# A change to a kernel

A Trainium2 kernel in raw Bass. Each change is traced through the code before it is run; then its result is given, and at the end why.

## The inputs

From the reference program:

~~~python
D_MODEL = 1024
BATCH = 1
SEQ = 256
DEPTH = 2
GRID_W = 64
CTX_LEN = 256
HEAD_DIM = 64
ROPE_THETA = 10000.0
Q_BLOCK = 128
EPS = 1e-6
B_WIDTH = D_MODEL // 4
B_GROUPS = 4
B_GROUP_DIM = B_WIDTH // B_GROUPS
POOL_WINDOWS = (2, 4, 8, 16)
A_WIDTH = D_MODEL - B_WIDTH
A_Q_HEADS = A_WIDTH // HEAD_DIM
A_KV_HEADS = A_Q_HEADS // 3
A_GROUP = A_Q_HEADS // A_KV_HEADS
A_KV_WIDTH = A_KV_HEADS * HEAD_DIM
A_IN_WIDTH = A_WIDTH + 2 * A_KV_WIDTH + B_WIDTH
D_CH = D_MODEL // 4
C_QK_DIM = HEAD_DIM
C_V_DIM = 2 * HEAD_DIM
C_WIDTH = D_MODEL - D_CH
C_HEADS = C_WIDTH // C_V_DIM
CONV_WIDTH = 31
C_IN_WIDTH = 3 * C_WIDTH + 2 * D_CH
FFN_HIDDEN = -(-8 * D_MODEL // (3 * 256)) * 256
ALPHA = (2.0 * DEPTH) ** 0.25
BETA = (8.0 * DEPTH) ** -0.25
F32 = jnp.float32
N_MEM = 256
N_MIXERS = 2
D_MIX = D_MODEL
ML_HEADS = 4
ML_HEAD_DIM = 192
ML_WIDTH = ML_HEADS * ML_HEAD_DIM
ML_CHUNK = 64
RG_WIDTH = 768
RG_BLOCKS = 8
RG_BLOCK_DIM = RG_WIDTH // RG_BLOCKS
RG_CONV = 4
RG_C = 8.0
def setup_inputs(seed=0):
    out = dict(first_inputs(seed))
    for name, value in second_inputs(seed + 1).items():
        if name != "x":
            out[name + "_2"] = value
    return out
def setup_inputs(seed=0):
    import zlib
    import numpy as np
    out = dict(_drawn_inputs(seed))
    spreads = {}
    factors = {'ab_q_gain': 8.0,
     'ab_k_gain': 8.0,
     'ab_pool_scale': 8.0,
     'cd_lambda_q1': 4.581,
     'cd_lambda_k1': 8.0,
     'cd_lambda_q2': 8.0,
     'cd_lambda_k2': 8.0,
     'cd_subln_gain': 8.0,
     'cd_conv_b': 8.0,
     'cd_conv_ln_g': 8.0,
     'cd_conv_ln_b': 8.0,
     'ada_b': 4.349,
     'mlstm_norm_g_2': 8.0,
     'rglru_conv_b_2': 7.358,
     'rglru_b_a_2': 22.698,
     'rglru_b_x_2': 8.0,
     'ln1_b_2': 3.363,
     'peer_w_q_2': 7.512,
     'peer_subkeys_2': 7.503,
     'peer_u_2': 8.0,
     'peer_v_2': 7.542,
     'ln2_b_2': 3.558}
    for name, (base, spread) in spreads.items():
        noise = np.random.default_rng([zlib.crc32(name.encode()), seed]).standard_normal(out[name].shape)
        drawn = base * np.exp(spread * noise) if base else spread * noise
        out[name] = __import__('jax').numpy.asarray(drawn.astype(out[name].dtype))
    for name, factor in factors.items():
        out[name] = (out[name] * factor).astype(out[name].dtype)
    return out
~~~

## The kernel

This version passes the check below. Parts that the changes do not touch are left out, as marked.

~~~python
import math
from contextlib import ExitStack
import numpy as np
import concourse.bass as bass
from concourse import mybir
ALU = mybir.AluOpType
ACT = mybir.ActivationFunctionType
F32 = mybir.dt.float32
F32R = mybir.dt.float32r
BF16 = mybir.dt.bfloat16
U32 = mybir.dt.uint32
AX_X = mybir.AxisListType.X
P = 128
D = 1024
T = 256
KD = D // P
DEPTH = 2
HD = 64
FFN = 2816
FH = FFN // P
# ... lines 21 to 33 left out
PH = 8
KEYS = 128
# ... lines 36 to 38 left out
R = 6
SPLIT = 3
QUARTER = D // 4
PHASES = 3
CTX, LAT = 0, 1
Q_ORDER = [0, 3, 1, 4, 2, 5, 6, 9, 7, 10, 8, 11]
def const_layout():
    at, off = {}, 0
# ... lines 47 to 49 left out
        at[name] = (off, off + n)
# ... lines 51 to 53 left out
    at, off = {}, 0
# ... lines 55 to 61 left out
        at[name] = (off, off + n)
        off += n
    return at, off
def stage_list():
    s = [("lambda", "va")]
    for l in range(2):
        s += [("ada0", "pav")] if l == 0 else []
        s += [("modulate0", "av")] if l == 0 else []
# ... lines 70 to 77 stand in the diff
        s += [(f"attend{l}", "pav"), (f"out{l}{LAT}", "pavg")]
    return s
# ... lines 80 to 99 left out
ROPE = {0: [(j, T) for j in range(8)], 1: [(j, 0) for j in range(6)] + [(j, T) for j in range(6, 12)]}
def project_tiles(l):
    return [(first + m, t0, nt, form) for first, n, t0, nt, form, _ in PROJECT[l] for m in range(n)]
QUERIES = 2 * PH
# ... lines 104 to 112 stand in the diff
        blocks.append((f"project{l}", tensor, 1, n))
        for _ in range(ADA_AFTER[l][n]):
# ... lines 115 to 133 left out
    return weight_blocks(tensor) + (QUERIES if tensor.startswith("peer") else 0)
def weight_blocks(tensor):
    return TILES[tensor.rstrip("01")]
def first_block(stage):
    total = 0
    for name, tensor, n, *_ in WEIGHTS:
        if name == stage:
            return total
        total += blocks_of(tensor, n)
    raise KeyError(stage)
# ... lines 144 to 149 left out
def after_output(stage, t, unit):
    return t * (unit + 1) + (first_block(stage) + 3 * unit + 1)
def split_before(stage):
    total = 0
    for name, tensor, n, *_ in WEIGHTS:
        if name == stage:
# ... lines 156 to 162 stand in the diff
        self.eng, self.sem, self.n = eng, sem, 0
    def __call__(self, ins):
# ... lines 165 to 169 left out
        self.at = 0
    def steps(self, eng, n, unit, step, phases=2):
        per = math.lcm(R // math.gcd(R, unit), phases)
        if self.at == 0 and n > per:
            self.steps(eng, per, unit, step, phases)
            self.steps(eng, n - per, unit, lambda i, par, b: step(i + per, par, b), phases)
            return
        turns = n // per
        if turns < 2:
            turns = 0
        base = self.at
        def blocks(k, it):
            out = []
            for b in range(unit):
                s = base + k * unit + b
                out.append((s % R, s // R + it * (per * unit // R), s + it * (per * unit), s % SPLIT))
            return out
        if turns:
            with eng.Fori(0, turns) as it:
                for k in range(per):
                    step(it * per + k, k % phases, blocks(k, it))
        for i in range(turns * per, n):
            step(i, i % phases, blocks(i, 0))
        self.at += n * unit
def program(nc, a, out, spread_rows):
    ctx = ExitStack()
    with ctx:
        def sb(name, shape, dt=F32):
            return ctx.enter_context(nc.sbuf_tensor(name, shape, dt))
        def sem(name):
            return ctx.enter_context(nc.semaphore(name))
        C_AT, C_N = const_layout()
        Q_AT, Q_N = param_layout()
        ring = sb("ring", [P, R, D])
# ... lines 204 to 217 left out
        x_split = sb("x_split", [P, 2, KD, T], F32R)
        h_split = sb("h_split", [P, PHASES, 2, T], F32R)
        ps = ctx.enter_context(nc.psum_tensor("ps", [P, 8, 512], F32))
# ... lines 221 to 223 left out
        def const(name, rows=P, lo_row=0):
            lo, hi = C_AT[name]
            return consts[lo_row:lo_row + rows, lo:hi]
        def param(name, i=0, rows=P, n=1):
            lo = Q_AT[name][0] + i
# ... lines 229 to 293 left out
        block_used = sem("block_used")
# ... lines 295 to 307 left out
        w_high, w_low = sem("weights_high"), sem("weights_low")
# ... lines 309 to 331 left out
        coef_made, coef_high, coef_ready, gelu_made = (sem(n) for n in (
# ... lines 333 to 342 left out
        def rg_sum(g):
            bank = (0, 1, 2, 3, 6, 7, 0, 1)[g // 2]
            return ps[0:RB, bank, (g % 2) * T:(g % 2 + 1) * T]
        def enter(eng, name):
            for e in "pavg":
                n = stages_of(e, name)
                if n:
                    eng.wait_ge(stage[e], n)
# ... lines 351 to 386 left out
        def out_tiles(l, n):
            lo = n * T if l == 0 else 0
            if l < 3:
                return [(mixed[:, k, lo:lo + T], P) for k in range(KD)]
            return [(mixed[:, k, 0:T], P) for k in (8, 9)] + [(mixed[0:RB, k, 0:T], RB) for k in range(NRB)]
# ... lines 392 to 399 left out
        def _(sp):
# ... lines 401 to 404 left out
            def fetch(t, i, blk):
                slot, _, seq, _ = blk
                src = t[i, :, :] if isinstance(i, int) else t[bass.ds(i, 1), :, :].rearrange("o p n -> (o p) n")
                if not isinstance(seq, int) or seq >= R:
                    sp.wait_ge(block_used, seq - (R - 1))
                sp.dma_start(ring[0:t.shape[1], slot, 0:t.shape[2]], src).then_inc(filled[slot], 16)
# ... lines 411 to 424 left out
            def stream_peer(l):
# ... lines 426 to 433 left out
                def routed_rows(j):
                    if j % READ == 4 and j // READ + 1 < -(-KEYS // READ):
                        sp.wait_ge(coef_made, KEYS * l + j - 4 + 1)
# ... lines 437 to 457 left out
        def _(pool):
# ... lines 459 to 527 left out
            for e in "pav":
                pool.wait_ge(stage[e], stages_of(e, f"out3{LAT}") + 1)
            pool.dma_start(out, x[:, LAT, :, :]).then_inc(stored, 16)
            pool.wait_ge(stored, 16)
        @block.tensor
        def _(pe):
            place = RingPlace()
            n_out = [0, 0]
            n_unit, n_ln, n_hid, n_mean, n_back, n_split, n_tile = [0], [0], [0], [0], [0], [0], [0]
            mm = nc.tensor.matmul
            def leave():
                pe.drain().then_inc(stage["p"], 1)
            def wait_filled(blk):
                slot, turn, _, _ = blk
                pe.wait_ge(filled[slot], (turn + 1) * 16)
            def ada_block(l, n, k, blk):
# ... lines 544 to 548 left out
                last.then_inc(block_used, 1)
# ... lines 550 to 556 left out
            def ada(l):
# ... lines 558 to 569 left out
                def one(n, par, b):
                    for k in range(KD):
# ... lines 572 to 575 left out
                        last.then_inc(block_used, 1)
# ... lines 577 to 583 left out
            def project(src, runs, fresh=False):
                for run, (_, n, t0, nt, form, width) in enumerate(runs):
                    def one(m, par, b):
# ... lines 587 to 605 left out
                        last.then_inc(block_used, 1)
# ... lines 607 to 619 left out
            def project_early(l):
                if l == 0:
                    enter(pe, "project0")
                tiles = project_tiles(l)
                out0, rope0 = len(project_tiles(0)) * l, len(ROPE[0]) * l
                def product(n, b):
                    _, t0, nt, form = tiles[n]
                    wait_filled(b)
                    if n >= 2:
                        pe.wait_ge(early_out, out0 + n - 1)
# ... lines 630 to 641 left out
                    last.then_inc(block_used, 1)
# ... lines 643 to 648 left out
                def partner(i):
# ... lines 650 to 652 left out
                    else:
                        pe.wait_ge(early_out, out0 + GLU + i + 1)
# ... lines 655 to 746 left out
            def passes(dst, w, at, rhs, first, final, shared=False):
                for i, (wp, rp) in enumerate(((0, 0), (0, 1), (1, 0))):
# ... lines 749 to 756 stand in the diff
                    if i == 0:
                        wait_filled(b[0])
                    else:
                        pe.wait_ge(w_low, base + i)
# ... lines 761 to 775 stand in the diff
                              start=(k == 0), stop=(k == KD - 1))
                last.then_inc(ln_var, 1)
                n_ln[0] += 1
            def token_rows(ph, b, first, final):
                for r in range(2):
                    for c in range(2):
                        for i, (hp, wp) in enumerate(((0, 0), (0, 1), (1, 0))):
                            last = mm(ps[:, 2 * r + c, :], h_split[:, ph, hp, r * P:(r + 1) * P],
                                      w_split[:, b[3], wp, c * 512:(c + 1) * 512],
                                      start=(first and i == 0), stop=(final and i == 2),
                                      skip_group_check=True)
                        if final and (r, c) != (1, 1):
                            last.then_inc(bank_ready, 1)
# ... lines 789 to 795 stand in the diff
                        split_ready(k)
                        for j, b in enumerate(blks):
                            if k == 0:
                                pe.wait_ge(w_low, b[2] + (w_base + 1))
                            last = passes(ps[:, 4, j * T:(j + 1) * T], b[3], k * P, [x_split[:, i, k, :] for i in range(2)],
                                          k == 0 and j == 0, k == KD - 1, shared=True)
                            if k == KD - 1:
                                last.then_inc(block_used, 1)
                    n_split[0] += 1
                def go_in(t, ph, blks):
                    if not isinstance(t, int) or t >= PHASES:
                        pe.wait_ge(hid_ready, t + (base - 2))
                    for j, b in enumerate(blks):
                        pe.wait_ge(w_low, b[2] + (w_base + 1))
                        for k in range(KD):
                            last = passes(ps[:, 4 + ph, j * T:(j + 1) * T], b[3], k * P,
                                          [x_split[:, i, k, :] for i in range(2)], k == 0, k == KD - 1)
                        last.then_inc(block_used, 1)
                def go_out(t, ph, b, first=False, final=False):
                    pe.wait_ge(hid_ready, t + (base + 1))
                    pe.wait_ge(w_low, b[2] + (w_base + 1))
# ... lines 817 to 820 left out
                place.steps(pe, 1, unit, lambda _, ph, b: go_in_first(b))
                place.steps(pe, 1, unit, lambda _, ph, b: go_in(1, 1, b))
                place.steps(pe, 1, unit + 1, lambda i, ph, b: both(0, 0, b, first=True))
                place.steps(pe, n - 3, unit + 1, lambda i, ph, b: both(i + 1, (ph + 1) % PHASES, b), PHASES)
                for t in (n - 2, n - 1):
# ... lines 826 to 833 stand in the diff
                    for r in range(2):
                        last = nc.tensor.transpose(wide[:, m, r * P:(r + 1) * P], by_token[:, r, m * P:(m + 1) * P],
# ... lines 836 to 923 left out
            def peer(l):
                name = f"hidden{l}"
                pe.wait_ge(subk_loaded, 16 * (l - 1))
                lb = l - 2
                base, first, w_base = 2 * PH * lb, first_block(name), split_before(name)
                def query(m, b):
# ... lines 930 to 935 left out
                    last.then_inc(block_used, 1)
                def score(m):
                    pe.wait_ge(q_kept, base + m + 1)
                    if m >= 4:
                        pe.wait_ge(k_best, PH * lb + m // 2 - 1)
# ... lines 941 to 944 left out
                def go_in(u, bank, blk, split):
                    if not isinstance(u, int) or u >= 2:
                        pe.wait_ge(gelu_made, u + (KEYS * lb - 1))
                    pe.wait_ge(w_low, split)
                    for k in range(KD):
# ... lines 950 to 958 stand in the diff
                    for half in range(2):
                        bank = 2 * (s % 2) + half
                        if s >= 2:
                            pe.wait_ge(g_kept, 2 * U_SPREAD * lb + 2 * (s - 2) + half + 1)
# ... lines 963 to 967 left out
                def turn_picks():
                    pe.wait_ge(k_pick, l - 1)
                    for t in range(2):
                        for i in range(3):
                            last = mm(single[:, t, i * P:(i + 1) * P], picks[:, i, t, :], const("ident"),
# ... lines 973 to 998 stand in the diff
                        turn_picks()
                    if 0 <= u - (QUERIES + U_PICK) < U_SPREAD:
                        spread(u - (QUERIES + U_PICK))
                    early_input(u)
# ... lines 1003 to 1009 stand in the diff
                place.steps(pe, 1, 1, lambda _, par, b: go_out(KEYS - 1, (KEYS - 1) % PHASES, b[0], final=True))
                turn_back(by_token_at[False])
                norm(name)
                leave()
            ada(0)
            for l in range(2):
                project_early(l)
                attend(l)
                if l == 0:
# ... lines 1019 to 1027 stand in the diff
                    project(x[:, LAT, :, :], PROJECT[2])
                else:
                    project(x[:, LAT, :, :], PROJECT[3][0:2], fresh=True)
                    rglru_gates(True)
                    project(x[:, LAT, :, :], PROJECT[3][2:3])
# ... lines 1033 to 1063 left out
        def _(act):
# ... lines 1065 to 1067 left out
            def leave():
                act.drain().then_inc(stage["a"], 1)
            def project(name, runs, at, done):
                done += first_block(name)
                for first, n, _, nt, _, width in runs:
                    def one(i):
                        for par in range(2):
                            act.wait_ge(block_used, 2 * i + (done + par + 1))
                            lo = at + (first + par) * 512
# ... lines 1077 to 1122 left out
            def project_early(l):
                enter(act, f"project{l}")
                for n, (j, _, nt, _) in enumerate(project_tiles(l)):
                    act.wait_ge(block_used, product_block(l, n) + 1)
# ... lines 1127 to 1156 left out
            def keep_ada(l, n, done):
                act.wait_ge(block_used, done)
# ... lines 1159 to 1161 left out
            def heads_squares(name, tiles):
                enter(act, name)
                for i in range(len(tiles) + 1):
                    if i < len(tiles):
# ... lines 1166 to 1168 left out
                        f(work[:, (i % 2) * 512:(i % 2) * 512 + n], tiles[i], ACT.Square).then_inc(squared, 1)
# ... lines 1170 to 1177 left out
            def attend(l):
# ... lines 1179 to 1217 left out
                heads(n - 1)
                n_unit[0] += n
# ... lines 1220 to 1232 stand in the diff
                    act.wait_ge(ln_scaled, KD * n_ln[0] + k + 1)
                    if follow != "shift":
                        shifted(s, ln, k12, k)
                    if follow == "shift":
                        f(x_split[:, 0, k, :], h2[:, k, :], ACT.Identity, bias=cols[:, 104 + k:105 + k]).then_inc(x_high, 1)
                    elif follow == "split":
                        f(x_split[:, 0, k, :], res[:, k, :], ACT.Identity, bias=param(f"ln{ln}b{k12}", k)).then_inc(x_high, 1)
                n_ln[0] += 1
            def high_of(b, lag, rows=P):
                slot, turn, seq, w = b
# ... lines 1243 to 1251 stand in the diff
            def first_highs(name):
                place.at = first_block(name)
# ... lines 1254 to 1259 stand in the diff
                base = n_hid[0]
                def high(b):
                    high_of(b, SPLIT - 1)
                def later(lo, hi):
                    for k in range(lo, hi):
                        act.wait_ge(ln_later, KD * n_later[0] + k + 1)
                        shifted(s, l, 1, k)
                    if (l, s) == (0, LAT):
                        modulate(1, lo, hi)
                    n_later[0] += hi == KD
                def one(t, ph):
                    act.wait_ge(block_used, after_input(name, t, unit))
                    if not isinstance(t, int) or t >= PHASES:
                        act.wait_ge(hid_ready, t + (base - 2))
                    f(gate[:, ph, :], ps[:, 4 + ph, T:2 * T], ACT.Silu).then_inc(gate_ready, 1)
# ... lines 1275 to 1282 stand in the diff
                        act.wait_ge(bank_ready, 3 * n_back[0] + i + 1)
                    else:
                        act.wait_ge(block_used, first_block(name) + blocks_in(name))
                    f(by_token[:, i // 2, (i % 2) * 512:(i % 2 + 1) * 512], ps[:, i, :], ACT.Copy).then_inc(rows_kept, 1)
                n_back[0] += 1
            def peer(l):
                name = f"hidden{l}"
                lb = l - 2
                first, w_base = first_block(name), split_before(name)
                high = high_of
                def gelu(u, at, bank, used):
                    act.wait_ge(block_used, used)
                    if not isinstance(u, int) or u >= AHEAD:
                        act.wait_ge(coef_made, u + (KEYS * lb + 1 - AHEAD))
                    dst = early[:, at, :] if isinstance(at, int) else \
                        early[:, bass.ds(at, 1), :].rearrange("p o t -> p (o t)")
                    f(dst, ps[:, 4 + bank, 0:T], ACT.Gelu).then_inc(gelu_made, 1)
                def early_gelu(u):
                    gelu(u, u, u % 2, first + (2 * u + 2 if u < QUERIES else u + QUERIES + 1))
                def spread_kept(s):
                    for half in range(2):
                        n = 2 * U_SPREAD * lb + 2 * s + half
                        act.wait_ge(g_ready, n + 1)
                        if s % 2 == 0 and half == 0 and s >= 4:
                            act.wait_ge(g_stored[s // 2 % 2], 16 * (T // WRITE // 2 * lb + s // 4))
# ... lines 1308 to 1310 left out
                    if s % 2:
                        act.wait_ge(g_kept, 2 * U_SPREAD * lb + 2 * s + 2)
                        act.dma_start(spread_rows[lb][:, s // 2, :, :], staged[:, s // 2 % 2, :, :])\
                            .then_inc(g_stored[s // 2 % 2], 16)
                for m in range(QUERIES):
                    act.wait_ge(block_used, first + 2 * m + 1)
                    if m >= 4:
                        act.wait_ge(k_score, 2 * PH * lb + m - 3)
# ... lines 1319 to 1321 left out
                for u in range(QUERIES, AHEAD - 2):
# ... lines 1323 to 1328 left out
                    if u == QUERIES + U_PICK - 2:
                        for t in range(2):
                            act.wait_ge(k_turn, 2 * lb + t + 1)
# ... lines 1332 to 1356 left out
            for l in range(2):
# ... lines 1358 to 1362 left out
                if l == 0:
                    enter(act, "modulate0")
                    modulate(0)
                    leave()
                project_early(l)
                attend(l)
# ... lines 1369 to 1376 stand in the diff
                enter(act, f"project{l}")
# ... lines 1378 to 1386 left out
                if l == 2:
# ... lines 1388 to 1407 left out
                    leave()
# ... lines 1409 to 1415 stand in the diff
            chain = Chain(dve, chain_v)
            place = RingPlace()
            n_unit, n_ln, n_follow, n_hid, n_sq, n_root, n_back, n_tile = [0], [0], [0], [0], [0], [0], [0], [0]
            v = nc.vector
            def leave():
                dve.drain().then_inc(stage["v"], 1)
# ... lines 1422 to 1444 left out
            def project_early(l):
# ... lines 1446 to 1465 left out
                else:
                    conv_taps(2 * len(ROPE[1]), CONV)
                    dve.wait_ge(conv_p, 1)
                    v.tensor_tensor(conved, conved, over(ps[:, 2, 0:T], 2), ALU.subtract).then_inc(conv_v, 1)
# ... lines 1470 to 1533 left out
            def biased(l, n):
# ... lines 1535 to 1542 left out
                if n in (1, 4):
                    dve.wait_ge(ada_out, 6 * l + n + 1)
                    v.tensor_scalar(mod[:, l, n * KD:(n + 1) * KD, :], mod[:, l, n * KD:(n + 1) * KD, :], 1.0, None,
# ... lines 1546 to 1552 stand in the diff
                    complete(name, k)
                    v.scalar_tensor_tensor(res[:, k, :], wide[:, k, :], mod[:, l, part_ * KD + k, j:j + 1],
                                           res[:, k, :], ALU.mult, ALU.add).then_inc(res_ready, 1)
            def complete(name, k):
                if name.startswith("hidden"):
# ... lines 1558 to 1561 left out
                else:
                    dve.wait_ge(block_used, first_block(name) + blocks_in(name))
# ... lines 1564 to 1568 left out
            def norm(name, s, ln, k12, follow=None, prepare=None):
                gain, shift = param(f"ln{ln}g{k12}", n=KD), param(f"ln{ln}b{k12}", n=KD)
                dve.wait_ge(ln_mean, n_ln[0] + 1)
                for q in range(4):
                    two = res[:, 2 * q:2 * q + 2, :]
                    v.tensor_tensor(two, two, over(pair[:, 0, 0:T], 2), ALU.subtract).then_inc(ln_centred, 1)
                if prepare:
                    prepare()
                if follow == "shift":
                    j = 1 if s == CTX else 0
                    scale2, shift2 = mod[:, ln, 4 * KD:5 * KD, j], mod[:, ln, 3 * KD:4 * KD, j]
                    v.tensor_tensor(cols[:, 96:96 + KD], gain, scale2, ALU.mult)
                    chain(v.tensor_tensor(cols[:, 104:104 + KD], shift, scale2, ALU.mult))
                    chain(v.tensor_tensor(cols[:, 104:104 + KD], cols[:, 104:104 + KD], shift2, ALU.add))
                    gain, shift = cols[:, 96:96 + KD], cols[:, 104:104 + KD]
                inverse_root(work[:, 4096:4096 + T])
                dve.wait_ge(ln_centred, 4 * (n_ln[0] + 1))
                scaled = h2 if follow == "shift" else res
                def low(k):
                    dve.wait_ge(x_high, KD * n_follow[0] + k + 1)
                    v.scalar_tensor_tensor(x_split[:, 1, k, :], scaled[:, k, :], shift[:, k:k + 1],
                                           x_split[:, 0, k, :].bitcast(F32), ALU.add, ALU.subtract).then_inc(x_low, 1)
                for k in range(KD):
                    v.scalar_tensor_tensor(scaled[:, k, :], res[:, k, :], gain[:, k:k + 1],
                                           work[:, 4096:4096 + T], ALU.mult, ALU.mult).then_inc(ln_scaled, 1)
                    if follow and k:
                        low(k - 1)
                if follow:
# ... lines 1597 to 1621 stand in the diff
                v.tensor_tensor(w_split[0:rows, w, 1, :], ring[0:rows, slot, :], w_split[0:rows, w, 0, :].bitcast(F32),
                                ALU.subtract).then_inc(w_low, 1)
            def hidden(name, n, unit, l):
                base, w_base = n_hid[0], split_before(name) - first_block(name)
                def low(b):
                    low_of(b, b[2] + (w_base + 1))
                def later(lo, hi):
                    for k in range(lo, hi):
                        v.scalar_tensor_tensor(res[:, k, :], res[:, k, :], param(f"ln{l}g1", k),
                                               work[:, 4096:4096 + T], ALU.mult, ALU.mult).then_inc(ln_later, 1)
                def one(t, ph):
                    dve.wait_ge(gate_ready, t + (base + 1))
                    swiglu(t, ph).then_inc(hid_made, 1)
                    dve.wait_ge(hid_made, t + (base + 1))
                    if not isinstance(t, int) or t >= PHASES:
                        dve.wait_ge(block_used, after_output(name, t - PHASES, unit))
                    v.tensor_copy(h_split[:, ph, 0, :], hid[:, ph, :]).then_inc(hid_high, 1)
                    dve.wait_ge(hid_high, t + (base + 1))
                    v.tensor_tensor(h_split[:, ph, 1, :], hid[:, ph, :], h_split[:, ph, 0, :].bitcast(F32),
                                    ALU.subtract).then_inc(hid_ready, 1)
                hidden_steps(dve, place, name, n, unit, low, one, later)
                n_hid[0] += n
# ... lines 1644 to 1785 left out
            def peer(l):
                name = f"hidden{l}"
                lb = l - 2
                base, first, w_base = PH * lb, first_block(name), split_before(name)
                low = low_of
# ... lines 1791 to 1847 left out
                by_head = top_w.rearrange("p t (h k) -> p h t k", h=PH)
                dve.wait_ge(k_place, base + PH)
# ... lines 1850 to 1856 stand in the diff
                chain(v.reciprocal(top_sum, top_sum))
                v.tensor_tensor(picks[:, 2].rearrange("p t (h k) -> p t h k", h=PH), w,
                                top_sum.unsqueeze(3).to_broadcast([P, 2, PH, TOPK]), ALU.mult)
# ... lines 1860 to 1870 stand in the diff
                    if s >= 2:
                        dve.wait_ge(g_ready, 2 * (n - 1))
                    v.tensor_tensor(hot_j[:, b], places, over(keys[:, 1, at], KEYS), ALU.is_equal).then_inc(hot_j_made, 1)
                    v.tensor_tensor(hot_i[:, b], over(key_row, GROUP),
                                    keys[:, 0, at].unsqueeze(2).to_broadcast([P, GROUP, KEYS]), ALU.is_equal)
# ... lines 1876 to 1884 left out
                def weighed(j, blk, lag):
                    if j % READ == 0:
                        g = j // READ
                        dve.wait_ge(g_read[g % 2], 16 * ((6, 5)[g % 2] * lb + g // 2 + 1))
                    dve.wait_ge(gelu_made, j + (KEYS * lb + 1))
# ... lines 1890 to 1893 left out
                    dve.wait_ge(coef_made, j + (KEYS * lb + 1))
                    dve.wait_ge(block_used, blk[2] - lag)
                    v.tensor_copy(h_split[:, ph, 0, :], coef[:, ph, :]).then_inc(coef_high, 1)
                    dve.wait_ge(coef_high, j + (KEYS * lb + 1))
                    v.tensor_tensor(h_split[:, ph, 1, :], coef[:, ph, :], h_split[:, ph, 0, :].bitcast(F32),
                                    ALU.subtract).then_inc(coef_ready, 1)
# ... lines 1900 to 1909 stand in the diff
                for j in range(PAIRS, KEYS):
                    place.steps(dve, 1, 1, lambda _, par, b: tail(j, b[0]))
                plain_sum(name)
                norm(name, LAT, l, 2)
# ... lines 1914 to 1938 left out
            def rows(n):
                dve.wait_ge(block_used, first_block("ada0") + (n + 1) * KD)
# ... lines 1941 to 1958 left out
            for l in range(2):
# ... lines 1960 to 1967 left out
                else:
# ... lines 1969 to 1984 stand in the diff
                    mlstm()
# ... lines 1986 to 1988 left out
                attend(l)
# ... lines 1990 to 1996 stand in the diff
    c = np.zeros((P, n), np.float32)
    def put(name, value):
        lo, hi = at[name]
        c[:value.shape[0], lo:hi] = value.reshape(value.shape[0], -1)
# ... lines 2001 to 2022 left out
    for g, w in enumerate(WINDOWS):
        lo, hi = np.clip(pos - w // 2, 0, T), np.clip(pos + (w - 1 - w // 2) + 1, 0, T)
# ... lines 2025 to 2050 left out
def lay_out(i):
    a = {}
    a["consts"] = constants()
    at, n = param_layout()
    prm = np.zeros((P, n), np.float32)
    def put(name, value):
        lo, hi = at[name]
# ... lines 2058 to 2069 left out
    for g in range(4):
        lo = (g % 2) * 64
# ... lines 2072 to 2138 left out
~~~

## The check

Each version is built for the chip and then run in the instruction-level simulator with its race detector on. The run must end, and the outputs must be finite and agree with the reference within bounds. A version can fail by a data race, a semaphore race, a deadlock, NaN or inf, wrong values, a read of memory that it has not written, or a refusal by the build. The simulator fills memory that was never written with NaN and refuses most reads of bytes that still belong to an earlier tile.

## Change 1, to the kernel above

~~~diff
--- before.py
+++ after.py
@@ -70,8 +70,7 @@
         s += [(f"project{l}", "pav")]
         s += [(f"attend{l}", "pavg" if l == 0 else "pav")]
         s += [("pool", "pv")] if l == 0 else [("subln", "pav")]
-        for n in ((CTX, LAT) if l == 0 else (LAT,)):
-            s += [(f"out{l}{n}", "pav")]
+        s += [(f"out{l}{CTX if l == 0 else LAT}", "pav")]
     for l in (2, 3):
         s += [(f"project{l}", "pav")]
         s += [("mlstm", "pavg"), ("mlstm_norm", "pav")] if l == 2 else []
@@ -104,9 +103,12 @@
 AHEAD = 60
 U_PICK, U_SPREAD = 8, 32
 EARLY = 2 * QUERIES + (AHEAD - QUERIES)
+PLAIN = [u for u in range(AHEAD) if u < 1 or QUERIES <= u < QUERIES + U_PICK or QUERIES + U_PICK <= u < QUERIES + U_PICK + U_SPREAD and u % 3 == 0]
 PAIRS = KEYS - AHEAD
 TILES = {"ffn": 3 * FH, "peer": 2 * KEYS}
 READ, WRITE = 12, 16
+def splits_to(u):
+    return u - sum(p < u for p in PLAIN)
 def project_weights(l, tensor, n_products):
     blocks, at = [], ADA_FIRST[l]
     for n in range(n_products):
@@ -156,7 +158,7 @@
             return total
         if name.startswith("out"):
             total += n - (tensor != "rg_out_r")
-        total += 0 if n else weight_blocks(tensor)
+        total += 0 if n else weight_blocks(tensor) - (len(PLAIN) if tensor.startswith("peer") else 0)
     raise KeyError(stage)
 class Chain:
     def __init__(self, eng, sem):
@@ -749,8 +751,10 @@
                     last = mm(dst, w_split[:, w, wp, at:at + P], rhs[rp], start=(first and i == 0),
                               stop=(final and i == 2), skip_group_check=shared)
                 return last
-            def out_project(name, tiles):
-                enter(pe, name)
+            def out_project(name, tiles, lo=0, hi=None):
+                hi = len(tiles) if hi is None else hi
+                if lo == 0 and name != f"out0{LAT}":
+                    enter(pe, name)
                 base = split_before(name)
                 def one(i, par, b):
                     rhs, rows = tiles[i]
@@ -761,15 +765,18 @@
                         pe.wait_ge(tile_low, n_tile[0] + i)
                     last = accumulate(i, rhs, b[0], rows, i == len(tiles) - 1)
                     last.then_inc(block_used, 1)
-                for i in range(len(tiles)):
+                for i in range(lo, hi):
                     place.steps(pe, 1, 1, lambda _, par, b: one(i, par, b))
-                n_tile[0] += len(tiles) - 1
-                norm(name)
-            def norm(name):
+                if hi == len(tiles):
+                    n_tile[0] += len(tiles) - 1
+                    norm(name)
+            def norm(name, between=None):
                 for k in range(KD):
                     pe.wait_ge(res_ready, KD * n_ln[0] + k + 1)
                     last = mm(pair[:, 0, 0:T], const("mean_d"), res[:, k, :], start=(k == 0), stop=(k == KD - 1))
                 last.then_inc(ln_mean, 1)
+                if between:
+                    between()
                 for k in range(KD):
                     pe.wait_ge(ln_squared, 4 * n_ln[0] + k // 2 + 1)
                     last = mm(pair[:, 1, 0:T], const("mean_d"), work[:, k * T:(k + 1) * T],
@@ -789,7 +796,7 @@
                 last.then_inc(block_used, 1)
             def split_ready(k):
                 pe.wait_ge(x_low, KD * n_split[0] + k + 1)
-            def hidden(name, n, unit):
+            def hidden(name, n, unit, between=None):
                 base, w_base = n_hid[0], split_before(name) - first_block(name)
                 def go_in_first(blks):
                     for k in range(KD):
@@ -826,8 +833,9 @@
                     place.steps(pe, 1, 1, lambda _, ph, b, t=t: go_out(t, t % PHASES, b[0], final=(t == n - 1)))
                 n_hid[0] += n
                 turn_back(by_token_at[True])
-                norm(name)
-                leave()
+                norm(name, between)
+                if between is None:
+                    leave()
             def turn_back(by_token):
                 pe.wait_ge(rows_kept, 4 * (n_back[0] + 1))
                 for m in range(KD):
@@ -950,9 +958,22 @@
                         last = passes(ps[:, 4 + bank, 0:T], blk[3], k * P, [x_split[:, i, k, :] for i in range(2)],
                                       k == 0, k == KD - 1)
                     last.then_inc(block_used, 1)
+                def plain_in(u, blk):
+                    wait_filled(blk)
+                    if u >= 2:
+                        pe.wait_ge(gelu_made, u + (KEYS * lb - 1))
+                    for k in range(KD):
+                        last = mm(ps[:, 4 + u % 2, 0:T], ring[:, blk[0], k * P:(k + 1) * P], x[:, LAT, k, :],
+                                  start=(k == 0), stop=(k == KD - 1))
+                    last.then_inc(block_used, 1)
+                def early_in(u, blk):
+                    if u in PLAIN:
+                        plain_in(u, blk)
+                    else:
+                        go_in(u, u % 2, blk, w_base + splits_to(u) + 1)
                 def go_out(j, ph, blk, opens=False, final=False):
                     pe.wait_ge(coef_ready, j + (KEYS * lb + 1))
-                    pe.wait_ge(w_low, blk[2] + (w_base - first - QUERIES + 1))
+                    pe.wait_ge(w_low, blk[2] + (w_base - first - EARLY + splits_to(AHEAD) + 1))
                     token_rows(ph, blk, opens, final)
                 def spread(s):
                     pe.wait_ge(hot_ready, U_SPREAD * lb + s + 1)
@@ -973,26 +994,26 @@
                                       start=True, stop=True)
                         last.then_inc(k_turn, 1)
                 def early_input(u):
-                    place.steps(pe, 1, 1, lambda _, par, b: go_in(u, u % 2, b[0], b[0][2] + (w_base - first - QUERIES + 1)))
+                    place.steps(pe, 1, 1, lambda _, par, b: early_in(u, b[0]))
                 def first_query_and_input(b):
                     wait_filled(b[0])
-                    pe.wait_ge(w_low, w_base + 1)
+                    wait_filled(b[1])
                     for k in range(KD):
-                        split_ready(k)
                         x_ready(k)
                         query_last = mm(single[:, 0, 0:T], ring[:, b[0][0], k * P:(k + 1) * P], x[:, LAT, k, :],
                                         start=(k == 0), stop=(k == KD - 1))
                         if k == KD - 1:
                             query_last.then_inc(block_used, 1)
-                        input_last = passes(ps[:, 4, 0:T], b[1][3], k * P, [x_split[:, i, k, :] for i in range(2)],
-                                            k == 0, k == KD - 1)
+                        input_last = mm(ps[:, 4, 0:T], ring[:, b[1][0], k * P:(k + 1) * P], x[:, LAT, k, :],
+                                        start=(k == 0), stop=(k == KD - 1))
                     input_last.then_inc(block_used, 1)
-                    n_split[0] += 1
                 place.steps(pe, 1, 2, lambda _, par, b: first_query_and_input(b))
+                split_ready(KD - 1)
+                n_split[0] += 1
                 score(0)
                 for m in range(1, QUERIES):
                     place.steps(pe, 1, 1, lambda _, par, b: query(m, b[0]))
-                    place.steps(pe, 1, 1, lambda _, par, b: go_in(m, m % 2, b[0], w_base + m + 1))
+                    place.steps(pe, 1, 1, lambda _, par, b: early_in(m, b[0]))
                     score(m)
                 for u in range(QUERIES, AHEAD):
                     if u == QUERIES + U_PICK - 3:
@@ -1003,7 +1024,7 @@
                 pe.wait_ge(g_kept, 2 * U_SPREAD * (lb + 1))
                 def both(j, ph, bank, b, opens=False):
                     go_out(j, ph, b[0], opens)
-                    go_in(j + AHEAD, bank, b[1], b[1][2] + (w_base - first - QUERIES + 1))
+                    go_in(j + AHEAD, bank, b[1], b[1][2] + (w_base - first - EARLY + splits_to(AHEAD) + 1))
                 place.steps(pe, 1, 2, lambda _, par, b: both(0, 0, 0, b, opens=True))
                 place.steps(pe, PAIRS - 1, 2, lambda i, par, b: both(i + 1, (par + 1) % PHASES, (par + 1) % 2, b), 6)
                 place.steps(pe, AHEAD - 1, 1, lambda i, par, b: go_out(i + PAIRS, (par + PAIRS) % PHASES, b[0]), 6)
@@ -1019,9 +1040,14 @@
                     pool_mix()
                 else:
                     means("subln", "mean_128", T, 6)
-                for n in ((CTX, LAT) if l == 0 else (LAT,)):
-                    out_project(f"out{l}{n}", out_tiles(l, n))
-                    hidden(f"hidden{l}{n}", FH, 2)
+                tiles = lambda n: out_tiles(l, n)
+                if l == 0:
+                    out_project(f"out0{CTX}", tiles(CTX))
+                    hidden(f"hidden0{CTX}", FH, 2, lambda: out_project(f"out0{LAT}", tiles(LAT), 0, 1))
+                    out_project(f"out0{LAT}", tiles(LAT), 1)
+                else:
+                    out_project(f"out1{LAT}", tiles(LAT))
+                hidden(f"hidden{l}{LAT}", FH, 2)
             for l in (2, 3):
                 if l == 2:
                     gates()
@@ -1220,13 +1246,15 @@
                 leave()
             def shifted(s, ln, k12, k):
                 f(x[:, s, k, :], res[:, k, :], ACT.Identity, bias=param(f"ln{ln}b{k12}", k)).then_inc(ln_x, 1)
-            def norm(name, s, ln, k12, follow=None, prepare=None):
+            def norm(name, s, ln, k12, follow=None, prepare=None, between=None):
                 if prepare:
                     prepare()
                 for q in range(4):
                     act.wait_ge(ln_centred, 4 * n_ln[0] + q + 1)
                     f(work[:, q * 2 * T:(q + 1) * 2 * T].rearrange("p (k t) -> p k t", k=2), res[:, 2 * q:2 * q + 2, :],
                       ACT.Square).then_inc(ln_squared, 1)
+                if between:
+                    between()
                 act.wait_ge(ln_var, n_ln[0] + 1)
                 root(work[:, 4096:4096 + T], pair[:, 1, 0:T], 0 if ln < 2 else 1)
                 for k in range(KD):
@@ -1243,9 +1271,9 @@
                 act.wait_ge(filled[slot], (turn + 1) * 16)
                 act.wait_ge(block_used, seq - lag)
                 f(w_split[0:rows, w, 0, :], ring[0:rows, slot, :], ACT.Copy).then_inc(w_high, 1)
-            def out_highs(name, tiles):
-                place.at = first_block(name) + 1
-                for i in range(1, len(tiles)):
+            def out_highs(name, tiles, lo=1, hi=None):
+                place.at = first_block(name) + lo
+                for i in range(lo, hi or len(tiles)):
                     tile, rows = tiles[i]
                     place.steps(act, 1, 1, lambda _, par, b: high_of(b[0], SPLIT - 1, rows))
                     f(h_split[0:rows, i % PHASES, 0, :], tile, ACT.Copy).then_inc(tile_high, 1)
@@ -1254,6 +1282,8 @@
                 for _ in range(SPLIT):
                     place.steps(act, 1, 1, lambda _, par, b: high_of(b[0], SPLIT - 1))
             def ahead(l, u):
+                if u in PLAIN:
+                    return
                 place.at = first_block(f"hidden{l}") + (2 * u + 1 if u < QUERIES else u + QUERIES)
                 place.steps(act, 1, 1, lambda _, par, b: high_of(b[0], 5 if 0 < u < QUERIES else SPLIT - 1))
             def hidden(name, n, unit, s, l):
@@ -1275,8 +1305,10 @@
                 hidden_steps(act, place, name, n, unit, high, one, later)
                 n_hid[0] += n
                 keep_rows(name, by_token_at[True])
-                norm(name, s, l, 2)
-                leave()
+                crossed = (l, s) == (0, CTX)
+                norm(name, s, l, 2, between=(lambda: out_highs(f"out0{LAT}", out_tiles(0, LAT), 1, SPLIT)) if crossed else None)
+                if s == LAT:
+                    leave()
             def keep_rows(name, by_token):
                 for i in range(4):
                     if i < 3:
@@ -1369,8 +1401,9 @@
                 if l == 1:
                     heads_squares("subln", [mixed[:, h, 0:T] for h in range(6)])
                 for n in ((CTX, LAT) if l == 0 else (LAT,)):
-                    enter(act, f"out{l}{n}")
-                    out_highs(f"out{l}{n}", out_tiles(l, n))
+                    if (l, n) != (0, LAT):
+                        enter(act, f"out{l}{n}")
+                    out_highs(f"out{l}{n}", out_tiles(l, n), 1 if (l, n) != (0, LAT) else SPLIT)
                     norm(f"out{l}{n}", n, l, 1, "shift", lambda: first_highs(f"hidden{l}{n}"))
                     hidden(f"hidden{l}{n}", FH, 2, n, l)
             for l in (2, 3):
@@ -1409,7 +1442,7 @@
                 attend(l)
                 enter(act, f"out{l}{LAT}")
                 out_highs(f"out{l}{LAT}", out_tiles(l, LAT))
-                norm(f"out{l}{LAT}", LAT, l, 1, "split", lambda: (ahead(l, 0), ahead(l, 1)))
+                norm(f"out{l}{LAT}", LAT, l, 1, "split", lambda: ahead(l, 1))
                 peer(l)
         @block.vector
         def _(dve):
@@ -1546,7 +1579,7 @@
                                     ALU.add)
             def gated_sum(name, s, l, part_):
                 j = 1 if s == CTX else 0
-                if name.startswith("hidden"):
+                if name.startswith("hidden") or name == f"out0{LAT}":
                     dve.wait_ge(ln_x, KD * n_ln[0])
                 chain(v.tensor_scalar(res[:, :, :], x[:, s, :, :], ALPHA, None, ALU.mult))
                 for k in range(KD):
@@ -1597,25 +1630,28 @@
                     low(KD - 1)
                     n_follow[0] += 1
                 n_ln[0] += 1
-            def out_lows(name, tiles):
-                place.at = first_block(name) + 1
+            def out_lows(name, tiles, lo=1, hi=None):
+                place.at = first_block(name) + lo
                 base = split_before(name)
-                for i in range(1, len(tiles)):
+                for i in range(lo, hi or len(tiles)):
                     tile, rows = tiles[i]
                     place.steps(dve, 1, 1, lambda _, par, b: low_of(b[0], base + i, rows))
                     dve.wait_ge(tile_high, n_tile[0] + i)
                     v.tensor_tensor(h_split[0:rows, i % PHASES, 1, :], tile, h_split[0:rows, i % PHASES, 0, :].bitcast(F32),
                                     ALU.subtract).then_inc(tile_low, 1)
-                n_tile[0] += len(tiles) - 1
+                if hi is None:
+                    n_tile[0] += len(tiles) - 1
             def first_lows(name):
                 place.at = first_block(name)
                 w_base = split_before(name) - first_block(name)
                 for _ in range(SPLIT):
                     place.steps(dve, 1, 1, lambda _, par, b: low_of(b[0], b[0][2] + (w_base + 1)))
             def early_low(l, u):
+                if u in PLAIN:
+                    return
                 name = f"hidden{l}"
                 place.at = first_block(name) + (2 * u + 1 if u < QUERIES else u + QUERIES)
-                place.steps(dve, 1, 1, lambda _, par, b: low_of(b[0], split_before(name) + u + 1))
+                place.steps(dve, 1, 1, lambda _, par, b: low_of(b[0], split_before(name) + splits_to(u) + 1))
             def low_of(b, split, rows=P):
                 slot, _, _, w = b
                 dve.wait_ge(w_high, split)
@@ -1850,7 +1886,6 @@
                 v.tensor_tensor(by_head, top, top[:, :, :, 0:1].to_broadcast([P, PH, 2, TOPK]), ALU.subtract)\
                     .then_inc(k_shift, 1)
                 key_of(PH - 2)
-                early_low(l, QUERIES + 4)
                 dve.wait_ge(k_exp, l - 1)
                 w = top_w.rearrange("p t (h k) -> p t h k", h=PH)
                 chain(v.tensor_reduce(top_sum, w, AX_X, ALU.add))
@@ -1860,11 +1895,8 @@
                 key_of(PH - 1).then_inc(k_pick, 1)
                 v.tensor_copy(key_row, const("iota"))
                 v.tensor_copy(places, const("iota").unsqueeze(2).to_broadcast([P, KEYS, GROUP]))
-                early_low(l, QUERIES + 5)
-                early_low(l, QUERIES + 6)
                 dve.wait_ge(k_keep, 2 * (l - 1))
                 tables()
-                early_low(l, QUERIES + 7)
                 def hot(s):
                     b, at = s % 2, slice(s * GROUP, (s + 1) * GROUP)
                     n = U_SPREAD * lb + s
@@ -1900,10 +1932,10 @@
                 def both(j, b):
                     weighed(j, b[0], 5)
                     for blk in b:
-                        low(blk, blk[2] + (w_base - first - QUERIES + 1))
+                        low(blk, blk[2] + (w_base - first - EARLY + splits_to(AHEAD) + 1))
                 def tail(j, blk):
                     weighed(j, blk, 2)
-                    low(blk, blk[2] + (w_base - first - QUERIES + 1))
+                    low(blk, blk[2] + (w_base - first - EARLY + splits_to(AHEAD) + 1))
                 place.at = first + EARLY
                 for j in range(PAIRS):
                     place.steps(dve, 1, 2, lambda _, par, b: both(j, b))
@@ -1969,16 +2001,20 @@
                     heads_norm("subln", [mixed[:, h, 0:T] for h in range(6)], param("subln"), 1.0 - LAM_INIT)
                 for s in ((CTX, LAT) if l == 0 else (LAT,)):
                     j = 1 if s == CTX else 0
-                    enter(dve, f"out{l}{s}")
-                    out_lows(f"out{l}{s}", out_tiles(l, s))
+                    if (l, s) != (0, LAT):
+                        enter(dve, f"out{l}{s}")
+                    out_lows(f"out{l}{s}", out_tiles(l, s), 1 if (l, s) != (0, LAT) else SPLIT)
                     gated_sum(f"out{l}{s}", s, l, 2)
                     norm(f"out{l}{s}", s, l, 1, "shift", lambda: first_lows(f"hidden{l}{s}"))
                     hidden(f"hidden{l}{s}", FH, 2, l)
                     gated_sum(f"hidden{l}{s}", s, l, 5)
-                    norm(f"hidden{l}{s}", s, l, 2)
+                    crossed = (l, s) == (0, CTX)
+                    norm(f"hidden{l}{s}", s, l, 2,
+                         prepare=(lambda: out_lows(f"out0{LAT}", out_tiles(0, LAT), 1, SPLIT)) if crossed else None)
                     if (l, s) == (0, LAT):
                         modulate(1)
-                    leave()
+                    if s == LAT:
+                        leave()
             for l in (2, 3):
                 if l == 2:
                     gates()
@@ -1990,7 +2026,7 @@
                 enter(dve, f"out{l}{LAT}")
                 out_lows(f"out{l}{LAT}", out_tiles(l, LAT))
                 plain_sum(f"out{l}{LAT}")
-                norm(f"out{l}{LAT}", LAT, l, 1, "split", lambda: (early_low(l, 0), early_low(l, 1)))
+                norm(f"out{l}{LAT}", LAT, l, 1, "split", lambda: early_low(l, 1))
                 peer(l)
 def constants():
     at, n = const_layout()
~~~

### Trace

1. Hunks in order.
- `stage_list`: layer 0 keeps one output stage, `out00`; `out01` is no longer a stage.
- `PLAIN`, `splits_to`, `split_before`: some early peer inputs are not split; w_high/w_low totals change.
- PE `out_project`: gains `lo`/`hi`; `n_tile` and norm run only at the end. PE `norm`/`hidden`: gain `between`; leave is conditional.
- PE peer: `plain_in` reads `ring` and `x` into banks 4/5; new w_low targets; `split_ready` is moved.
- PE main: `out01` tile 0 is placed inside the norm of `hidden00`.
- ACT: `norm` gains `between`; `out_highs` takes a range; `ahead` skips PLAIN; enter/leave are conditional; prepare holds only `ahead(l, 1)`.
- DVE: `gated_sum` waits ln_x for `out01`; `out_lows` takes a range; `early_low` skips PLAIN; five `early_low` calls go; low targets change; enter/leave are conditional.

2. Size of PLAIN. QUERIES=16, U_PICK=8, U_SPREAD=32. Members: 0; 16..23 (8); multiples of 3 in 24..55, namely 24, 27, ..., 54 (11). The total is 20. `splits_to(60)` = 40. Peer splits per layer = 256 − 20 = 236 = 108 inputs + 128 outputs, which is what `split_before` adds. So `out3` and `hidden3` bases match the w_low increments.

3. Split targets in the early part. u=1: `splits_to(1)`=0, target w_base+1, the first split on both ACT and DVE. u=15: target w_base+15. u=25: PLAIN below 25 is 0, 16..23, 24 = 10, target w_base+16, directly after u=15. u=59: 59−20+1 = 40. First pair: EARLY=32+44=76; seq = first+76 gives w_base − 76 + 76 + 40 + 1 = w_base+41 in PE and DVE alike, and its second block gets +42. The numbers are continuous.

4. Could a skipped block break w_split reuse? The slot is seq % 3. u=1 is at first+3 with lag 5: block_used ≥ first−2 covers first−3, the same slot; first+0 is a query and does not use w_split. u=2 at first+5 needs block_used ≥ first, covering first−1. u=25 at first+41 waits first+39, covering everything up to first+38. With plain blocks in between, the older user is covered even earlier. No overlap.

5. The removed `early_low(l, 20..23)` calls name only PLAIN members, so they would return at once. The remaining calls in left-out lines pass through the same test in `ahead` and `early_low`.

6. `plain_in`: `wait_filled(blk)` replaces the filled wait that ACT made. The slot is refilled only at block_used ≥ seq−5, and that increment follows the last matmul. Bank: u=16 writes bank 4 after gelu_made ≥ KEYS·lb+15, which is gelu 14, the last reader of that bank. u=17 uses bank 5 and needs gelu 15. Operands are both F32 in SBUF with P rows, and the output is 256 fp32, half a bank. The first trip has `x_ready(k)` for each k, so later reads of `x` are ordered too. `norm` with follow "split" writes `x` from the same `res` plus bias as `x_split`, so the values agree, with no split rounding.

7. `first_query_and_input`: bank 4 is now reached without `split_ready`. Could an earlier reader still be there? The x of k=0 follows ln_scaled, which follows the root's read of the variance bank and DVE's read of the mean. All `wide` reads came before. `split_ready(KD - 1)` comes after both blocks and before input 1, so all eight x_low are in before `x_split` is read; `n_split` rises once.

8. One dependency did weaken: block_used first+1 used to imply all eight x_low, and now implies only ln_x. ACT's query copy and gelu 0 could then precede DVE's `low(7)`, which reads `res` and `x_split`. It matters only if their destinations (`early`, the kept query) share bytes with those. The allocations are left out, so this stays open and carries no verdict.

9. Layer 0 stages. PE `hidden00` has `between`, so no leave; `hidden01` leaves. ACT and DVE leave at `s == LAT`. One leave per engine, one stage entry. Layer 1 has one entry and one leave. `enter` is skipped for `out01` on all three. Whether left-out code names `out01` as a stage is not visible.

10. PE `between`: tile 0 of `out01` writes `wide`. Old readers are DVE's gated sum, and mean k=7 waited for res_ready of k=7, so `wide` is free. The mean's and variance's `pair` was already live beside `wide` in the earlier norm code, where means start while `wide` is read for later k only through res_ready, so the accumulation is undisturbed if they are disjoint; the aliases' definitions are left out. `mixed` for LAT was already held through `hidden00` before the change.

11. ACT `between`: let fb = first block of `out01`. i=1 waits block_used ≥ fb−1, i=2 waits fb; `keep_rows` had already waited fb. h_split phases 1 and 2 last served t=19 and t=20, both finished. i=3 waits fb+1; i=4 (phase 1) waits fb+2, so tile 1 is done. DVE `prepare`: w_high base+1, then tile_high 7+1, 7+2. `n_tile` is not raised in the first call (hi=3), then by 7 in the second. PE waits tile_low 7+i, with `n_tile` 7 until the end. Consistent.

12. Is there a cycle? DVE centres first, then waits for ACT's highs; ACT squares need only ln_centred, then it does the highs, then waits ln_var; PE needs tile 0 filled and the squares. Tiles 1 and 2 need seq−5 for the fetch: fb−4 and fb−3, long reached. Nothing waits backwards.

13. Waits lost with enter/leave. `res`: `gated_sum(out01)` waits ln_x ≥ 8·2 = 16; ACT gives 8 in `later` and 8 in the `hidden00` norm. That covers ACT's reads of `res`. `work` squares: ACT waited ln_var of `hidden00` before squaring for `out01`. `work[4096:]`: ACT waited all ln_scaled. `x_split`: PE's hidden reads ended before that norm. `h2` and `cols`: DVE waited x_high of `out00`. `pair`: the new mean waits res_ready, which follows ln_x 16 and so the root's read. ACT reading `x[:, CTX]` in `modulate(1, ...)`, a same-engine read after write: the chain ln_x → DVE → ln_centred → ACT orders it.

14. Forecast: every printed count lines up, and no certain fault is found. The riskiest new access is `res` being rewritten for `out01` without a stage barrier, closed by `dve.wait_ge(ln_x, KD * n_ln[0])`. The remaining doubt is the aliasing of step 8 and the other left-out lines. The version is expected to pass.

Verdict before the run: it passes the check (chance of passing: 80 in 100).

### Result

The version passed the check. It also gave the right result on a Trainium2 chip.

## Why change 1 passed

A near version deadlocked:

~~~text
DeadlockException: Deadlock detected!
simulate(): machine quiescent with 15 timeline(s) still parked — deadlock:
  Core 0: DVE waits for ACT, ACT waits for PE, PE waits for DVE.
  The program has branches, so an instruction said to be still to come may never run.
  Core 0: DVE is stuck at I-18791 (Reciprocal, kernel.py:1455): rooted (Sem205) i
~~~

From that version to this one (the hunks that bear on the fault; 4 others are left out):

~~~diff
--- before.py
+++ after.py
@@ -1044,6 +1044,6 @@
                 if l == 0:
                     out_project(f"out0{CTX}", tiles(CTX))
-                    hidden(f"hidden0{CTX}", FH, 2, lambda: out_project(f"out0{LAT}", tiles(LAT), 0, 2))
-                    out_project(f"out0{LAT}", tiles(LAT), 2)
+                    hidden(f"hidden0{CTX}", FH, 2, lambda: out_project(f"out0{LAT}", tiles(LAT), 0, 1))
+                    out_project(f"out0{LAT}", tiles(LAT), 1)
                 else:
                     out_project(f"out1{LAT}", tiles(LAT))
@@ -1254,4 +1254,6 @@
                     f(work[:, q * 2 * T:(q + 1) * 2 * T].rearrange("p (k t) -> p k t", k=2), res[:, 2 * q:2 * q + 2, :],
                       ACT.Square).then_inc(ln_squared, 1)
+                if between:
+                    between()
                 act.wait_ge(ln_var, n_ln[0] + 1)
                 root(work[:, 4096:4096 + T], pair[:, 1, 0:T], 0 if ln < 2 else 1)
@@ -1304,5 +1306,6 @@
                 n_hid[0] += n
                 keep_rows(name, by_token_at[True])
-                norm(name, s, l, 2)
+                crossed = (l, s) == (0, CTX)
+                norm(name, s, l, 2, between=(lambda: out_highs(f"out0{LAT}", out_tiles(0, LAT), 1, SPLIT)) if crossed else None)
                 if s == LAT:
                     leave()
@@ -1401,5 +1404,5 @@
                     if (l, n) != (0, LAT):
                         enter(act, f"out{l}{n}")
-                    out_highs(f"out{l}{n}", out_tiles(l, n))
+                    out_highs(f"out{l}{n}", out_tiles(l, n), 1 if (l, n) != (0, LAT) else SPLIT)
                     norm(f"out{l}{n}", n, l, 1, "shift", lambda: first_highs(f"hidden{l}{n}"))
                     hidden(f"hidden{l}{n}", FH, 2, n, l)
@@ -2000,10 +2004,12 @@
                     if (l, s) != (0, LAT):
                         enter(dve, f"out{l}{s}")
-                    out_lows(f"out{l}{s}", out_tiles(l, s))
+                    out_lows(f"out{l}{s}", out_tiles(l, s), 1 if (l, s) != (0, LAT) else SPLIT)
                     gated_sum(f"out{l}{s}", s, l, 2)
                     norm(f"out{l}{s}", s, l, 1, "shift", lambda: first_lows(f"hidden{l}{s}"))
                     hidden(f"hidden{l}{s}", FH, 2, l)
                     gated_sum(f"hidden{l}{s}", s, l, 5)
-                    norm(f"hidden{l}{s}", s, l, 2)
+                    crossed = (l, s) == (0, CTX)
+                    norm(f"hidden{l}{s}", s, l, 2,
+                         prepare=(lambda: out_lows(f"out0{LAT}", out_tiles(0, LAT), 1, SPLIT)) if crossed else None)
                     if (l, s) == (0, LAT):
                         modulate(1)
~~~

The easiest place to break is the crossing inside the norm of `hidden0{CTX}`. PE issues part of `out0{LAT}` between `ln_mean` and the variance matmuls that raise `ln_var`. Anything PE waits for there must not depend on `ln_var`; this rule comes from the code's own waits.

The passing version closes it with `out_project(f"out0{LAT}", tiles(LAT), 0, 1)`: only tile 0, which waits for `wait_filled(b[0])`. Tile 1 would wait for `w_low` and `tile_low`.

The near version passed `0, 2`, while its split work for tile 1 stood in `out_highs` and `out_lows` after the norm. PE waited in tile 1 for DVE's low part. DVE was in the norm at the `Reciprocal`, with `rooted` named, waiting for ACT's root. ACT waited for `ln_var`, which PE had not reached. That is the printed cycle, DVE to ACT to PE to DVE; the exact waits of ACT and PE are likely, since the message names only DVE's.

The passing version also moves tiles 1 and 2's splits into the norm: ACT's `between()` stands before `act.wait_ge(ln_var, n_ln[0] + 1)`, DVE's `prepare` before `inverse_root`. These highs wait for at most `block_used` = the first block of `out01`, already reached in `keep_rows`. Whether those moves alone would free the `0, 2` form is not run.

The trace in hindsight. The forecast was right. Step 12 decided it: PE inside the norm needs tile 0 filled and the squares, and both split hooks stand before the waits that depend on `ln_var`. Step 11 supplied its counts, `block_used` at fb−1 and fb for tiles 1 and 2, and `tile_high` at 7+1 and 7+2; they recount correctly. Step 14 ranked the rewrite of `res` as riskiest, while the near run shows the order of waits as the place that broke. Steps 8, 9 and 10 rested on left-out allocations, stage names and the places of `wide` and `pair`; the passing check, and the right result on the chip, show no fault there in the runs made. Step 13's ordering of `modulate` also leans on left-out lines.

To carry over. When work of a later stage is slipped between two halves of a norm on one engine, list each wait of the inserted work and check that its producer on every other engine comes before that engine's own wait for the norm's second half.
